# A change to a kernel

A Trainium2 kernel in raw Bass. Each change is traced through the code before it is run; then its result is given, and at the end why.

## The inputs

From the reference program:

~~~python
D_MODEL = 2048
BATCH = 1
SEQ = 256
DEPTH = 2
GRID_W = 64
CTX_LEN = 256
HD = 64
H_A = 8
D_A = H_A * HD
H_B = 12
HKV_B = 4
D_B = H_B * HD
KV_B = HKV_B * HD
H_C = 6
NOPE_C = 128
ROPE_DIM = 64
QK_C = NOPE_C + ROPE_DIM
V_C = 128
D_C = H_C * V_C
Q_LORA = 768
KV_LORA = 512
D_MIX = D_A + D_B + D_C
N_IN = 3 * D_A + D_B + 2 * KV_B + Q_LORA + KV_LORA + ROPE_DIM + D_MIX
NA_ROWS = 8
NA_COLS = 16
SW_WINDOW = 128
SW_BLOCK = 128
Q_BLOCK = 128
ROPE_BASE = 10000.0
ADA_SCALE = 0.5
EPS = 1e-6
NEG_INF = -1e30
DEPTH_2 = 1
N_META = 16
POOL_WIDTH = D_MODEL
POOL_WINDOWS = (2, 4, 8, 16)
N_POOL_GROUPS = len(POOL_WINDOWS)
POOL_GROUP = POOL_WIDTH // N_POOL_GROUPS
CONV_WIDTH = D_MODEL
CONV_K = 3
N_BRANCHES = 2
FFN_HIDDEN = ((8 * D_MODEL // 3 + 255) // 256) * 256
IN_PROJ_WIDTH = POOL_WIDTH + 3 * CONV_WIDTH + N_BRANCHES * D_MODEL
_drawn_inputs = setup_inputs
def setup_inputs(seed=0):
    out = dict(first_inputs(seed))
    for name, value in second_inputs(seed + 1).items():
        if name != "x":
            out[name + "_2"] = value
    return out
def setup_inputs(seed=0):
    import zlib
    import numpy as np
    out = dict(_drawn_inputs(seed))
    spreads = {}
    factors = {'norm_w': 8.0,
     'b_ada': 8.0,
     'qn_a': 8.0,
     'kn_a': 8.0,
     'rpb_a': 8.0,
     'qn_b': 8.0,
     'kn_b': 8.0,
     'sink_b': 8.0,
     'qa_norm': 8.0,
     'kva_norm': 8.0,
     'w_qb': 3.327,
     'qn_c': 8.0,
     'kn_c': 8.0,
     'norm_mix_g_2': 2.993,
     'b_gate_2': 8.0,
     'pool_scale_2': 47.021,
     'norm_ffn_g_2': 20.173,
     'norm_final_g_2': 7.772}
    for name, (base, spread) in spreads.items():
        noise = np.random.default_rng([zlib.crc32(name.encode()), seed]).standard_normal(out[name].shape)
        drawn = base * np.exp(spread * noise) if base else spread * noise
        out[name] = __import__('jax').numpy.asarray(drawn.astype(out[name].dtype))
    for name, factor in factors.items():
        out[name] = (out[name] * factor).astype(out[name].dtype)
    return out
~~~

## The kernel

This version passes the check below. Parts that the changes do not touch are left out, as marked.

~~~python
import concourse.bass as bass
import numpy as np
from concourse import mybir
F32 = mybir.dt.float32
F32R = mybir.dt.float32r
ALU = mybir.AluOpType
ACT = mybir.ActivationFunctionType
AXX = mybir.AxisListType.X
P = 128
D = 2048
DT = D // P
L = 256
DEPTH = 2
# ... lines 14 to 26 left out
NEG = -1e30
BIG = 3e38
CH = 1024
RAW = 4
# ... lines 31 to 37 stand in the diff
UNITS = (("B", 0), ("B", 1), ("C", 0), ("B", 2), ("B", 3), ("C", 1), ("B", 4), ("B", 5), ("A", 0), ("C", 2), ("A", 1),
         ("A", 2), ("A", 3))
def rows_of(kind, tile):
    return {"A": [tile], "B": [4 + tile], "C": [10 + 2 * tile, 11 + 2 * tile]}[kind]
Y_ORDER = [y for unit in UNITS for y in rows_of(*unit)]
def table(fields):
    at, out = 0, {}
# ... lines 45 to 48 left out
CONST, NCONST = table([
    ("ident", P), ("fold", HD), ("band", 5 * P), ("cols", GRID_W), ("cos", 2 * HD), ("sin", 2 * HD), ("mean", 1), ("sum4", 2),
    ("eps", 1)])
PARAM, NPARAM = table([
    ("b_ada", 2 * 48), ("norm_w", 2 * DT), ("qn_a", 2), ("kn_a", 2), ("qn_b", 2), ("kn_b", 2),
# ... lines 54 to 56 left out
class Sig:
    known = False
    def __init__(self, nc, name, step=1):
        self.sem, self.step, self.n, self.table = nc.alloc_semaphore(name), step, 0, {}
    def up(self, *keys):
        self.n += self.step
        for k in keys:
            self.table[k if isinstance(k, tuple) else (k,)] = self.n
        return self.sem, self.step
    def at(self, *key):
        return self.sem, self.table[key] if Sig.known else 0
    def last(self):
        return self.sem, self.n
class Quiet:
    def then_inc(self, sem, step):
        return self
    def wait_ge(self, sem, n):
        return self
# ... lines 75 to 78 left out
class Group:
    def __init__(self, kind, layer, index, kt, width, cols, n, x, pieces, source, ready=None):
        self.kind, self.layer, self.index, self.kt, self.width, self.cols = kind, layer, index, kt, width, cols
        self.n, self.x, self.pieces, self.source, self.ready = n, x, pieces, source, ready
        self.kpc = CH // width
        self.nch = -(-kt // self.kpc)
        self.base = self.before = self.after = self.id = None
X_KINDS = ("ckv", "cq0", "cq1", "kvb", "qb", "ka", "qa", "va", "wqb", "wkvb")
def cols_of(a, n, step=HD):
    return [(c, c + step) for c in range(a, a + n, step)]
def layer_groups(l):
    qa, ka, va = 0, 512, 1024
    qb, kb, vb = 1536, 2304, 2560
    cq, ckv, kpe, z = 2816, 3584, 4096, 4160
    nq = L if l else 2 * L
    tq, tk = nq // P, 4
    hb = [(qb + h * HD, qb + h * HD + HD) for h in B_ORDER]
# ... lines 96 to 109 stand in the diff
    for i in range(3):
        second.append(Group("wkvb", l, i, 4, 512, cols_of(512 * i, 512), 512, "ckv", tk + 2, "w_kvb",
                            "ckv" if i == 0 else None))
    for i in range(4):
        third.append(Group("wout", l, i, DT, 512, [(512 * i, 512 * i + 512)], nq, "y", 4, "w_out",
                           "y" if i == 0 else None))
    return first, second, third
def tail_groups():
# ... lines 118 to 120 left out
    for g in range(4):
        mix.append(Group("u", None, g, DT, 512, span(512 * g), L + WINDOWS[g], "hn", 4, "w_in_2", "hn_mix" if g == 0 else None))
    for j in range(4):
        mix.append(Group("gc", None, j, DT, 512, span(2 * D + 512 * j), L + 2, "hn", 1, "w_in_2"))
        if j == 0:
            for g in range(4):
                mix.append(Group("ya", None, g, 4, 512, [(0, 512)], L, "pooled", 1, "pool_w_2", "pooled"))
        mix.append(Group("v", None, j, DT, 512, span(3 * D + 512 * j), L + 2, "hn", 1, "w_in_2"))
        mix.append(Group("gb", None, j, DT, 512, span(D + 512 * j), L, "latent", 4, "w_in_2"))
    for j in range(4):
        mix.append(Group("ga", None, j, DT, 512, span(4 * D + 512 * j), L, "latent", 4, "w_in_2"))
        mix.append(Group("gbr", None, j, DT, 512, span(5 * D + 512 * j), L, "latent", 1, "w_in_2"))
        mix.append(Group("mix", None, j, DT, 512, span(512 * j), L, "conv", 4, "conv_out_w_2",
                         "conv" if j == 0 else None))
    for j in range(4):
        mix.append(Group("wo", None, j, DT, 512, span(512 * j), L, "mixed", 4, "w_o_2", "mixed" if j == 0 else None))
    for g in range(FT // 2):
        ffn.append(Group("ffn", None, g, DT, 512, [(256 * g, 256 * g + 256), (FFN + 256 * g, FFN + 256 * g + 256)], L,
# ... lines 139 to 144 left out
        self.kind, self.tile = UNITS[unit]
        self.layer, self.s, self.unit, self.stream, self.qt = layer, s, unit, stream, qt
        self.nk = 256 if stream else 512
        self.k0 = 256 if stream else 0
# ... lines 149 to 157 left out
class Plan:
    def __init__(self):
        self.steps, self.splits, self.groups, self.loads = [], [], [], []
        self.pending, self.turn, self.owner = [], 0, {0: None, 4: None}
        self.queue, self.at, self.left = [], 0, {}
    def add(self, *step):
        self.steps.append(step)
    def split(self):
        if self.at < len(self.queue):
            g, c = self.queue[self.at]
            self.at += 1
            m = len(self.splits)
            self.splits.append((g, c, len(self.loads)))
            self.loads.append((g, c))
            self.add("split", m)
    def enqueue(self, groups):
        for g in groups:
            g.id, g.m0 = len(self.groups), len(self.queue)
            self.groups.append(g)
            self.queue += [(g, c) for c in range(g.nch)]
    def gemm(self, groups):
        for _ in self.chunks(groups):
            pass
    def chunks(self, groups, made_before=0):
        for g in groups:
            g.base = 4 * self.turn
            self.turn ^= 1
            g.before, self.owner[g.base] = self.owner[g.base], g
        for g, after in zip(groups, groups[1:] + [None]):
            g.after, g.starts = None, True
            done = 0
            waiting, self.pending = self.pending, []
            made = made_before if g is groups[0] else 0
            for c in range(g.nch):
                if g.ready in ("h", "hn_mix", "hn_ffn", "cq", "y"):
# ... lines 193 to 199 stand in the diff
                    self.split()
                if c == g.nch - 1 and after is not None and done == len(waiting):
                    g.after = after
                self.add("chunk", g, c)
                if g.kind in ("wout", "wo", "down") and g.index == 2 and c == 0:
                    self.add("sqrt_table")
                upto = -(-(c + 1) * len(waiting) // g.nch)
                for p in waiting[done:upto]:
                    self.add("evac", *p)
                done = upto
                yield c
            self.pending = [(g, p) for p in range(g.pieces)]
        for g in groups:
            if g.after is not None:
                g.after.starts = False
    def flush(self):
        for p in self.pending:
            self.add("evac", *p)
        self.pending = []
    def ada(self, g, c):
        self.add("ada", g, c, len(self.loads))
        self.loads.append(("ada", g, c))
def make_plan():
    pl = Plan()
    every = []
    layers = [layer_groups(l) for l in range(DEPTH)]
    mix, ffn = tail_groups()
    for first, second, third in layers:
        every += first + second + third
# ... lines 229 to 245 stand in the diff
            pl.add("ada_turn", full.pop())
    def ada_some(n):
        for _ in range(n):
# ... lines 249 to 259 stand in the diff
        pl.add("barrier", ("gemm", l))
        pl.left[l] = pl.owner
        pl.turn, pl.owner = 0, {0: None, 4: None}
        slots = slots_of(l)
        for s in range(len(slots)):
            if s:
                pl.add("score", l, slots, s)
            ada_turn()
            if s < len(ADA_PACE[l]):
                ada_some(ADA_PACE[l][s])
# ... lines 270 to 272 left out
            if s >= len(slots) - 3:
                pl.add("make", third[0], s - len(slots) + 3)
        chunks = pl.chunks(third, 3)
        for s in range(len(slots), len(slots) + 4):
            pl.add("att", l, slots, s)
            next(chunks)
# ... lines 279 to 284 stand in the diff
    pl.flush()
    pl.add("ffn")
    pl.gemm(ffn)
# ... lines 288 to 290 left out
def build(nc, d):
    pl = make_plan()
# ... lines 293 to 298 left out
    a_ev, v_ev, p_ev, e_ev = sig("a_ev"), sig("v_ev"), sig("p_ev"), sig("e_ev")
# ... lines 300 to 314 left out
        at = place[0]
# ... lines 316 to 323 left out
    param = own("param", [P, NPARAM])
    ada = own("ada", [P, 2 * 48, 2])
    amul = own("amul", [P, DT, 2])
# ... lines 327 to 343 left out
    HF = sb("hi_f", [P, DT, 512], F32, block)
# ... lines 345 to 354 left out
    SC = sb("scr", [P, 12, 512], F32, s_at)
# ... lines 356 to 379 left out
    SCALED = sb("scaled", [P, DT, L], F32, hn_at + 4 * N2 * 4)
    CV = sb("cv", [P, 4, N2 + 2], F32, block + 5 * NB)
    PS = nc.alloc_psum_tensor("ps", [P, 8, 512], F32)
# ... lines 383 to 413 left out
    def parts(g, k):
# ... lines 415 to 418 left out
        if g.x == "ckv":
# ... lines 420 to 427 left out
    def p_of(t, h):
        if t.s % 3 < 2:
            return PB[:, t.s % 3, h, 0:t.nk]
        return whi_f[:, idle_split[t.layer] % RING, 512 * h:512 * h + t.nk]
    idle_split = [next(g.m0 + LEAD for g in pl.groups if g.kind == "wout" and g.layer == l) for l in range(DEPTH)]
    def pt_of(t, h):
        if t.stream:
            return PTC[:, h, :, :]
        if t.layer and t.unit % 2:
# ... lines 437 to 446 stand in the diff
    def norm_tiles(l):
        return {"qa": (T_QA, wq[:, 4 * l:4 * l + 1]), "ka": (T_KA, Pm("kn_a", l)),
                "qb": (T_QB, wq[:, 4 * l + 1:4 * l + 2]), "cq1": (T_QB + 4, wq[:, 4 * l + 1:4 * l + 2]),
# ... lines 450 to 452 left out
    def squares_of(tag):
        if tag == "x":
            return SC[:, 5, :], [SC[:, 6, :], SC[:, 7, :]], 512, 5, DT
        if tag == 0:
            return SC[:, 5, :], [SC[:, 6, :], SC[:, 7, :]], 512, 3, DT - 4
# ... lines 458 to 468 left out
    def sync_engine(SP):
        SP.dma_start(param[:, :], d["param"]).then_inc(*param_in.up("in"))
        for n, what in enumerate(pl.loads):
            s = n % RAW
            if n >= RAW:
                was = pl.loads[n - RAW]
                if was[0] == "ada":
# ... lines 476 to 478 left out
            width = CH
            if what[0] != "ada":
                g, c = what
                width = min(g.kpc, g.kt - c * g.kpc) * g.width
            SP.dma_start(raw[:, s, 0:width], d["stream"][n][:, 0:width]).then_inc(*raw_in[s].up(n))
# ... lines 484 to 487 left out
            SP.wait_ge(*out_out[j].at("out"))
    def tensor_engine(PE):
        def ada_chunk(g, c, n):
# ... lines 491 to 496 stand in the diff
                PE.wait_ge(*v_ev.at("ada", g - 2 if g < ADA_FIRST else g - 1))
            for j in range(2):
                k = 2 * c + j
                t = 32 * (k % 4)
                mm = PE.matmul(PS[t:t + 32, ada_bank(g), :], cond[:, k, :], raw[:, n % RAW, 512 * j:512 * j + 512],
                               start=k < 4, stop=k >= 12, tile_position=(0, t))
            mm.then_inc(*ada_used.up((g, c)))
        def ada_turn(g):
            PE.wait_ge(*a_ev.at("arow", g))
            for m in range(4):
                mm = PE.matmul(PS[:, ada_bank(g), 2 * m:2 * m + 2], arow_of(g)[:, m * P:(m + 1) * P], C("sum4"),
                               start=True, stop=True)
            mm.then_inc(*e_ev.up(("ada", g)))
        def mean(tag, buf, first, last, *keys):
            n, bank = squares_of(tag)[2:4]
            for t, a, w in token_tiles(n):
                mm = PE.matmul(PS[0:w, bank, t:t + 1], buf[:, a:a + w], C("mean"), start=first and t == 0, stop=last,
# ... lines 514 to 522 left out
        def ready(g, k):
# ... lines 524 to 527 left out
            elif g.ready == "ckv":
# ... lines 529 to 539 left out
        def banks_left(g):
            for e in drains[g.kind]:
                PE.wait_ge(*{"a": a_ev, "v": v_ev, "p": p_ev}[e].at("free", g.id))
# ... lines 543 to 548 stand in the diff
            PE.wait_ge(*lo.at(g.id, c))
            if c == 0 and g.starts:
                banks_free(g)
            if c == 0 and g.kind == "wout" and g.index < 2:
                attention_left(g.layer, g.index)
            ks = range(c * g.kpc, min(g.kt, (c + 1) * g.kpc))
            for j, k in enumerate(ks):
                ready(g, k)
                if k == g.kt - 1 and g.after is not None:
                    banks_free(g.after)
                w0 = j * g.width
                xh, xl = parts(g, k)
                if g.kind in X_KINDS:
                    wh, wl = whi[:, s, w0:w0 + g.width], wlo[:, s, w0:w0 + g.width]
                    for t in range(g.n // P):
                        o = PS[:, g.base + t, 0:g.width]
                        xt = slice(P * t, P * t + P)
# ... lines 566 to 568 left out
                else:
                    for t in range(g.width // P):
                        o = PS[:, g.base + t, 0:g.n]
                        w = slice(w0 + t * P, w0 + t * P + P)
# ... lines 573 to 580 left out
        def evac(g, p):
# ... lines 582 to 589 left out
            elif g.kind in X_KINDS and g.kind != "va":
# ... lines 591 to 597 left out
                PE.wait_ge(*v_ev.at("made", *key))
# ... lines 599 to 610 left out
            elif g.kind in ("wout", "wo", "down"):
                tag = {"wout": l, "wo": "wo", "down": "down"}[g.kind]
                k = 4 * g.index + p
                acc, bufs, _, bank, npool = squares_of(tag)
# ... lines 615 to 623 left out
        def attention_left(l, half):
            slots = slots_of(l)
            last = len(slots) - 1
            if half == 0:
                PE.wait_ge(*maxed.at(l, last, 1))
            else:
                PE.wait_ge(*v_copied.at(l, last))
                PE.wait_ge(*a_copied.at(l, last))
                PE.wait_ge(*y_made.at(l, slots[last].unit, slots[last].stream))
                PE.wait_ge(*v_ev.at("ada", 19 if l == 0 else 23))
        def score(l, slots, s):
# ... lines 635 to 641 left out
            qs, ks = slice(t.q0, t.q0 + P), slice(t.k0, t.k0 + t.nk)
# ... lines 643 to 680 left out
        def att(l, slots, s):
            if s >= 4 and slots[s - 4].ends_stream:
                values(l, slots, s - 4)
            if 2 <= s < len(slots) + 2:
                t = slots[s - 2]
                for h in range(2):
# ... lines 687 to 689 left out
                    for kt in range(t.nk // P):
                        mm = PE.transpose(PS[:, 4 + h, kt * P:kt * P + P], p_of(t, h)[:, kt * P:kt * P + P], ident)
                    mm.then_inc(*turned.up((l, s - 2, h)))
        for st in pl.steps:
            if st[0] == "ada":
                ada_chunk(*st[1:])
            elif st[0] == "ada_turn":
                ada_turn(st[1])
            elif st[0] == "chunk":
                chunk(*st[1:])
            elif st[0] == "evac":
                evac(*st[1:])
# ... lines 702 to 705 left out
            elif st[0] == "mean":
                PE.wait_ge(*p_ev.at("sq", "x", DT - 1))
                PE.wait_ge(*const_in.at("in"))
# ... lines 709 to 719 stand in the diff
                PE.wait_ge(*v_ev.at("rstd", tag))
            elif st[0] == "final":
                rstd_rows("down")
# ... lines 723 to 729 left out
    def barrier(eng, name, at):
        for s in by_engine[name]:
            s.table["bar", at] = s.n
        for other, sigs in by_engine.items():
            if other != name and eng is not None:
# ... lines 735 to 740 left out
    first_last = [next(g for g in pl.groups if g.kind == "va" and g.layer == l) for l in range(DEPTH)]
    def scalar_engine(AC):
        def split(m):
            g, c, n = pl.splits[m]
            s, r = m % RING, n % RAW
            width = min(g.kpc, g.kt - c * g.kpc) * g.width
            AC.wait_ge(*raw_in[r].at(n))
            if m in idle_split:
                l = idle_split.index(m)
                AC.wait_ge(*turned.at(l, max(t.s for t in slots_of(l) if t.s % 3 == 2), 1))
            if m >= RING:
                was = pl.splits[m - RING]
                AC.wait_ge(*used.at(was[0].id, was[1]))
            AC.activation(whi[:, s, 0:width], raw[:, r, 0:width], ACT.Copy).then_inc(*hi.up((g.id, c)))
        def ada_row(g):
            AC.wait_ge(*ada_used.at(g, 7))
            if g:
                AC.wait_ge(*e_ev.at("ada", g - 1))
            AC.activation(arow_of(g), PS[:, ada_bank(g), :], ACT.Copy).then_inc(*a_ev.up(("arow", g)))
        def square(tag, k):
            acc, bufs, n, _, npool = squares_of(tag)
# ... lines 762 to 780 left out
        def make_h(l, k):
# ... lines 782 to 789 left out
            AC.wait_ge(*a_ev.last())
            if k == 0 and l:
                AC.wait_ge(*used.at("done", layer_last[l - 1].id))
            AC.activation(HH[:, k, :], SC[:, 3 + i, :], ACT.Copy).then_inc(*a_ev.up(("h", l, k)))
# ... lines 794 to 797 left out
        def evac(g, p):
# ... lines 799 to 801 left out
            if g.kind == "z":
# ... lines 803 to 805 left out
                AC.activation(SC[:, 8 + p, 0:g.n], PS[:, g.base + p, 0:g.n], ACT.Silu).then_inc(
# ... lines 807 to 870 left out
        def kpe(g, p):
            l = g.layer
            if p == 0:
                AC.activation(SC[:, 7, :], PS[:, g.base, :], ACT.Copy).then_inc(*a_ev.up(("kpt", l)))
                AC.wait_ge(*e_ev.at("kpt", l))
            t = p
            AC.activation(SC[:, 5, t * HD:(t + 1) * HD], PS[:, g.base, t * P:t * P + HD], ACT.Copy).then_inc(
# ... lines 878 to 882 left out
        def heads(g, p):
            l, nt = g.layer, g.n // P
            if p < nt:
# ... lines 886 to 905 left out
                elif g.kind == "wkvb":
# ... lines 907 to 910 left out
                    AC.activation(VC[:, t, 2 * P * g.index:2 * P * g.index + 2 * P].rearrange("p (h c) -> p h c", c=P),
                                  v[:, :, P:256], ACT.Copy, scale=rq[:, t, 2:3]).then_inc(*a_ev.up(("read", *key)))
                else:
                    AC.activation(sq, src, ACT.Square).then_inc(*a_ev.up(("sqh", *key), ("read", *key)))
                if g.kind not in ("ckv", "cq0"):
# ... lines 916 to 919 left out
                    AC.activation(ssq[:, j, 0:n], ssq[:, j, 0:n], ACT.Sqrt, bias=C("eps"), scale=1.0 / d_).then_inc(
# ... lines 921 to 958 left out
        def latent_roots(l):
            AC.wait_ge(*v_ev.at("rq_sum", l))
            AC.activation(rq[:, :, 0], rq[:, :, 0], ACT.Sqrt, bias=C("eps"), scale=1.0 / Q_LORA)
            AC.activation(rq[:, :, 2], rq[:, :, 2], ACT.Sqrt, bias=C("eps"), scale=1.0 / KV_LORA).then_inc(
                *a_ev.up(("rq_root", l)))
        def make_cq(l, k):
# ... lines 965 to 969 left out
            AC.activation(cq_parts(k)[0][:, 0:n], T[:, T_CQ + k, 0:n], ACT.Copy, scale=Pm("qa_norm", 6 * l + k)).then_inc(
                *a_ev.up(("cq", l, k)))
        def make_kv(l, k):
            AC.activation(ckv_parts(k)[0], T[:, T_CKV + k, :], ACT.Copy, scale=Pm("kva_norm", 4 * l + k)).then_inc(
                *a_ev.up(("ckv", l, k)))
        def make_y(l, j):
# ... lines 976 to 978 left out
            if j == DT - 1:
                AC.wait_ge(*e_ev.at("ada", 19 if l == 0 else 23))
            AC.wait_ge(*y_made.at(l, *unit_of(l, y)))
            AC.activation(HH[:, j, 0:n], y_rows(y)[:, 0:n], ACT.Copy).then_inc(*a_ev.up(("y_hi", l, j)))
        def score(l, slots, s):
            t = slots[s]
            st_ = stat[:, s % 4, :, :]
            for h in range(2):
                p_ = p_of(t, h)
                AC.wait_ge(*maxed.at(l, s, h))
                ins = AC.activation(p_, p_, ACT.Exp, bias=st_[:, 0, h:h + 1], scale=-1.0, accum_out=st_[:, 1, h:h + 1])
# ... lines 990 to 993 left out
        def att(l, slots, s):
            if 2 <= s < len(slots) + 2:
# ... lines 996 to 998 left out
                if prior is not None:
                    AC.wait_ge(*valued.at(l, prior, t.stream))
                AC.activation(pt_of(t, 1)[:, :, P * t.qt:P * t.qt + P],
                              PS[:, 5, 0:t.nk].rearrange("p (a b) -> p a b", b=P), ACT.Copy).then_inc(
                    *a_copied.up((l, s - 2)))
        for st in pl.steps:
            if st[0] == "start":
                AC.wait_ge(*param_in.at("in"))
                AC.wait_ge(*p_ev.at("cond0"))
                a0 = PARAM["cond"][0]
                AC.activation(cond[:, :, 0:2], param[:, a0:a0 + 2 * DT].rearrange("p (a b) -> p a b", b=2),
                              ACT.Silu).then_inc(*a_ev.up(("cond",)))
                AC.wait_ge(*const_in.at("in"))
                AC.wait_ge(*x_in.at("in"))
            elif st[0] == "split":
# ... lines 1014 to 1020 stand in the diff
            elif st[0] == "tail":
                root(1)
            elif st[0] == "ffn":
# ... lines 1024 to 1026 left out
            elif st[0] == "make":
# ... lines 1028 to 1040 left out
            elif st[0] == "evac":
                evac(*st[1:])
# ... lines 1043 to 1053 left out
    def unit_of(l, y):
        return next(u for u, unit in enumerate(UNITS) if y in rows_of(*unit)), 0 if l else 1
# ... lines 1056 to 1061 left out
    def vector_engine(VE):
        def mine(ins, *keys):
            return ins.then_inc(*v_ev.up(*keys))
        def split(m):
            g, c, n = pl.splits[m]
            s, r = m % RING, n % RAW
            width = min(g.kpc, g.kt - c * g.kpc) * g.width
            VE.wait_ge(*hi.at(g.id, c))
            if g.kind == "kpe":
                v = whi[:, s, 0:width].rearrange("p (a b) -> p a b", b=P)[:, :, HD:P]
                w_ = raw[:, r, 0:width].rearrange("p (a b) -> p a b", b=P)[:, :, HD:P]
                VE.tensor_tensor(v, w_, v.bitcast(F32), ALU.subtract).then_inc(*lo.up((g.id, c)))
                return
            VE.tensor_tensor(wlo[:, s, 0:width], raw[:, r, 0:width], whi[:, s, 0:width].bitcast(F32),
                             ALU.subtract).then_inc(*lo.up((g.id, c)))
        def ada_add(g):
# ... lines 1078 to 1086 stand in the diff
            n, bank = squares_of(tag)[2:4]
            VE.wait_ge(*a_ev.at("root", tag))
            full, rest = n // P, n % P
            ins = VE.reciprocal(ssq[:, 0, 0:full], ssq[:, 0, 0:full])
            if rest:
                ins = VE.reciprocal(ssq[0:rest, 0, full:full + 1], ssq[0:rest, 0, full:full + 1])
            ins.then_inc(*v_ev.up(("recip", tag)))
# ... lines 1094 to 1106 stand in the diff
            for t in range(2):
                c = slice(256 * t, 256 * t + 256)
                ins = VE.scalar_tensor_tensor(SC[:, 1 + k % 2, c], T[:, k, c], amul[:, k, t:t + 1], SC[:, 0, c],
# ... lines 1110 to 1118 stand in the diff
                *v_ev.up(("h", l, k)))
        def scaled_out(k):
            VE.tensor_scalar(SCALED[:, k, :], RES[:, k, META:], Pm("norm_final", k), None, ALU.mult).then_inc(*v_ev.up())
# ... lines 1122 to 1136 left out
        def evac(g, p):
# ... lines 1138 to 1142 left out
            elif g.kind == "wout":
# ... lines 1144 to 1146 left out
                for t in range(1 if l else 2):
                    c = slice(256 * t, 256 * t + 256)
# ... lines 1149 to 1152 left out
            elif g.kind in ("wo", "down"):
# ... lines 1154 to 1156 left out
                if g.kind == "down" and k < DT - 4:
                    VE.wait_ge(*v_ev.last())
                    scaled_out(k)
            elif g.kind == "u":
# ... lines 1161 to 1169 left out
                while step < w_:
# ... lines 1171 to 1174 left out
                    VE.wait_ge(*v_ev.last())
# ... lines 1176 to 1193 left out
            elif g.kind == "gb":
# ... lines 1195 to 1200 left out
                for tap in (1, 2):
                    VE.wait_ge(*v_ev.last())
                    VE.scalar_tensor_tensor(Y, CV[:, p, META - 2 + tap:N2 - 2 + tap], Pm("conv_w", DT * tap + k), Y,
                                            ALU.mult, ALU.add).then_inc(*v_ev.up())
                VE.wait_ge(*v_ev.last())
# ... lines 1206 to 1215 left out
            elif g.kind == "mix":
# ... lines 1217 to 1224 left out
                VE.wait_ge(*v_ev.last())
# ... lines 1226 to 1239 left out
        def heads(g, p):
            l, nt = g.layer, g.n // P
            if p < nt:
# ... lines 1243 to 1252 left out
                if g.kind in ("ckv", "cq0"):
                    VE.wait_ge(*a_ev.at("read", *key))
                    VE.tensor_copy(q, src).then_inc(*v_ev.up(("made", *key)))
                elif g.kind in heads_at:
# ... lines 1257 to 1264 left out
                    VE.wait_ge(*v_ev.last())
# ... lines 1266 to 1269 left out
                    if g.kind in rope_kind and lat:
# ... lines 1271 to 1273 left out
                        VE.wait_ge(*v_ev.last())
                        VE.tensor_tensor(q3, q3, r[:, 0:n * HD].rearrange("p (h c) -> p h c", c=HD), ALU.add).then_inc(
                            *v_ev.up(("made", *key)))
                else:
                    VE.wait_ge(*a_ev.at("sqh", *key))
                    if g.kind == "wqb":
# ... lines 1280 to 1283 left out
                        VE.wait_ge(*v_ev.last())
# ... lines 1285 to 1288 left out
                        VE.wait_ge(*v_ev.last())
                        VE.tensor_scalar(ssq[:, j, 2:4], ssq[:, j, 0:2], rq[:, t, 0:1], None, ALU.mult).then_inc(
                            *v_ev.up())
                        VE.wait_ge(*v_ev.last())
# ... lines 1293 to 1295 left out
                        if lat:
# ... lines 1297 to 1302 left out
                            VE.wait_ge(*v_ev.last())
# ... lines 1304 to 1310 left out
                    else:
                        VE.tensor_reduce(ssq[:, j, 0:2], sq[:, 0:256].rearrange("p (h c) -> p h c", c=P), AXX,
                                         ALU.add).then_inc(*v_ev.up())
                        VE.wait_ge(*v_ev.last())
# ... lines 1315 to 1318 left out
                        VE.wait_ge(*v_ev.last())
                        VE.tensor_scalar(ssq[:, j, 2:4], ssq[:, j, 0:2], rq[:, t, 2:3], None, ALU.mult).then_inc(
                            *v_ev.up())
                        VE.wait_ge(*v_ev.last())
# ... lines 1323 to 1339 left out
        def latent_norms(l):
# ... lines 1341 to 1344 left out
            VE.wait_ge(*v_ev.last())
            VE.tensor_tensor(rq[:, :, 1], rq[:, :, 0], rq[:, :, 0], ALU.mult).then_inc(*v_ev.up())
            VE.tensor_tensor(rq[:, :, 3], rq[:, :, 2], rq[:, :, 2], ALU.mult).then_inc(*v_ev.up())
            VE.wait_ge(*v_ev.last())
# ... lines 1349 to 1354 left out
        def make_kv(l, k):
            a, b = ckv_parts(k)
            VE.wait_ge(*a_ev.at("ckv", l, k))
# ... lines 1358 to 1366 left out
        def score(l, slots, s):
            t = slots[s]
            for h in range(2):
# ... lines 1370 to 1375 left out
                first = nsink[:, i:i + 1] if t.kind == "B" else BIG
                VE.tensor_tensor_reduce(p_of(t, h), PS[:, 2 * (s % 2) + h, 0:t.nk], mask_of(t, h), -1.0, first, ALU.add,
                                        ALU.min, stat[:, s % 4, 0, h:h + 1]).then_inc(*maxed.up((l, s, h)))
        def att(l, slots, s):
            if 1 <= s <= len(slots):
# ... lines 1381 to 1383 left out
                if t.kind == "B":
                    VE.tensor_tensor(st_[:, 1, :], st_[:, 1, :], st_[:, 3, :], ALU.add).then_inc(*v_ev.up())
                    VE.wait_ge(*v_ev.last())
                VE.reciprocal(st_[:, 2, :], st_[:, 1, :]).then_inc(*v_ev.up())
                VE.wait_ge(*v_ev.last())
# ... lines 1389 to 1391 left out
            if 2 <= s < len(slots) + 2:
# ... lines 1393 to 1395 left out
                if prior is not None:
                    VE.wait_ge(*valued.at(l, prior, t.stream))
                VE.tensor_copy(pt_of(t, 0)[:, :, P * t.qt:P * t.qt + P],
                               PS[:, 4, 0:t.nk].rearrange("p (a b) -> p a b", b=P)).then_inc(*v_copied.up((l, s - 2)))
            t = finished(slots, s)
            if t is not None:
                VE.wait_ge(*valued.at(l, t.unit, t.stream))
                ys = rows_of(t.kind, t.tile)
                n = slice(256 * t.stream, 256 * t.stream + 256) if t.kind == "C" else slice(0, L if l else 2 * L)
# ... lines 1405 to 1411 left out
        for st in pl.steps:
            if st[0] == "start":
                VE.wait_ge(*param_in.at("in"))
                for l in range(DEPTH):
                    for j, (name, scale) in enumerate((("qn_a", HD ** -0.5), ("qn_b", HD ** -0.5),
                                                       ("qn_n", QK_C ** -0.5), ("qn_r", QK_C ** -0.5))):
                        VE.tensor_scalar(wq[:, 4 * l + j:4 * l + j + 1], Pm(name, l), float(scale), None, ALU.mult)
                s0 = PARAM["sink"][0]
                VE.tensor_scalar(nsink[:, :], param[:, s0:s0 + 2 * H_B], -1.0, None, ALU.mult).then_inc(*v_ev.up(("wq",)))
                VE.wait_ge(*v_ev.last())
                VE.wait_ge(*const_in.at("in"))
            elif st[0] == "split":
                split(st[1])
# ... lines 1425 to 1431 stand in the diff
                rstd("wo", T2[:, 1, :])
            elif st[0] == "make":
                g, k = st[1:]
# ... lines 1435 to 1444 left out
            elif st[0] == "evac":
                evac(*st[1:])
# ... lines 1447 to 1454 left out
            elif st[0] == "final":
# ... lines 1456 to 1458 left out
                VE.wait_ge(*v_ev.last())
                rstd("down", T4[:, 1, :])
# ... lines 1461 to 1464 left out
    layer_last = [None] * DEPTH
# ... lines 1466 to 1468 left out
    def pool_engine(PO):
        def square(tag, k):
            acc, bufs, n, _, npool = squares_of(tag)
            if 1 <= k < npool:
                PO.wait_ge(*a_ev.at("sq", tag, k))
                if k > 1:
                    PO.wait_ge(*p_ev.last())
# ... lines 1476 to 1478 left out
        def make_rope(l):
# ... lines 1480 to 1483 left out
            PO.wait_ge(*p_ev.last())
            for kind, scale in ((0, HD ** -0.5), (2, QK_C ** -0.5)):
                v = rope[:, kind, :, :]
                PO.tensor_scalar(v, v, float(scale), None, ALU.mult).then_inc(*p_ev.up(("rope", l)))
            PO.wait_ge(*p_ev.last())
        def swap(dst, src, n, kind, t, *keys):
            w_ = rope[:, kind, 1, t * HD:(t + 1) * HD].rearrange("p (b c) -> p b c", c=32)
            PO.wait_ge(*p_ev.last())
# ... lines 1492 to 1522 left out
        def kpe(g, t):
# ... lines 1524 to 1532 left out
            PO.wait_ge(*p_ev.last())
# ... lines 1534 to 1545 left out
        def mask_bias(l, t):
            PO.wait_ge(*bias_in[t].at(l))
            v = bias[t][:, 0:8, :].rearrange("p a (b c) -> p (a b) c", c=GRID_W)
            PO.tensor_tensor(v, v, C("cols").unsqueeze(1).to_broadcast([P, 4 * H_A, GRID_W]), ALU.add).then_inc(
                *p_ev.up(("bias", l, t)))
        for st in pl.steps:
# ... lines 1552 to 1560 left out
            elif st[0] == "evac":
                g, p = st[1:]
                if g.kind == "z":
                    i = 4 * g.index + p
                    PO.wait_ge(*a_ev.at("z", g.layer, i))
                    PO.dma_start(d["z"][i][:, 0:g.n], SC[:, 8 + p, 0:g.n]).then_inc(*z_out[p].up((g.layer, g.index)))
# ... lines 1567 to 1588 left out
            elif st[0] == "attended":
                l, slots = st[1:]
                last = slots[-1]
                PO.wait_ge(*valued.at(l, last.unit, last.stream))
# ... lines 1593 to 1599 left out
                else:
                    PO.wait_ge(*y_made.at(l, last.unit, last.stream))
# ... lines 1602 to 1619 left out
def constants():
# ... lines 1621 to 1636 left out
    put("cols", np.where((kc >= start) & (kc < start + NA_COLS), 0.0, NEG).astype(np.float32))
# ... lines 1638 to 1646 left out
    put("mean", np.full((P, 1), 1 / D, np.float32))
# ... lines 1648 to 1653 left out
def pack(inputs):
# ... lines 1655 to 1657 left out
    y_rows = list(range(512)) + [512 + h * HD + e for h in B_ORDER for e in range(HD)] + list(range(1280, 2048))
    y_rows = [r for y in Y_ORDER for r in y_rows[y * P:y * P + P]]
    w_out = f["w_out"][:, y_rows, :]
# ... lines 1661 to 1668 stand in the diff
            if g.layer is not None:
                w = w[g.layer]
            if g.source == "pool_w_2":
                w = w[g.index]
            k0, nk, cols, width = c * g.kpc, min(g.kpc, g.kt - c * g.kpc), g.cols, g.width
        blk = w[k0 * P:(k0 + nk) * P].reshape(nk, P, -1)
        dst = stream[n, :, :nk * width].reshape(P, nk, width)
        at = 0
        for a, b in cols:
# ... lines 1678 to 1680 left out
    def put(name, v):
        a, b = PARAM[name]
        par[:, a:b] = v
    def cols(v):
        return v.reshape(-1, P).T
    put("b_ada", cols(f["b_ada"]))
    put("norm_w", cols(f["norm_w"]))
    for n in ("qn_a", "kn_a", "qn_b", "kn_b"):
        put(n, np.tile(f[n].T, (2, 1)))
    put("qa_norm", cols(f["qa_norm"]))
    put("kva_norm", cols(f["kva_norm"]))
# ... lines 1692 to 1697 left out
    put("norm_mix", cols(f["norm_mix_g_2"]))
# ... lines 1699 to 1739 left out
~~~

## The check

Each version is built for the chip and then run in the instruction-level simulator with its race detector on. The run must end, and the outputs must be finite and agree with the reference within bounds. A version can fail by a data race, a semaphore race, a deadlock, NaN or inf, wrong values, a read of memory that it has not written, or a refusal by the build. The simulator fills memory that was never written with NaN and refuses most reads of bytes that still belong to an earlier tile.

## Change 1, to the kernel above

~~~diff
--- before.py
+++ after.py
@@ -31,7 +31,9 @@
 RING = 3
 LEAD = 2
 ADA_FIRST = 8
-ADA_PACE = ([8, 0] + [4, 2, 2, 0] * 11, [8, 0] + [2, 2, 2, 2, 0, 0] * 3)
+ADA_ORDER = [0, 4, 1, 5, 2, 6, 3, 7] + list(range(8, 24))
+ADA_BETWEEN = 20
+ADA_PACE = ([8, 0] + [4, 2, 2, 0] * 11, [8, 0] + [2, 2, 2, 2, 0, 0] * 2)
 B_ORDER = [h for g in (0, 6) for a in range(g, g + 3) for h in (a, a + 3)]
 T_QB, T_KB, T_VB, T_QA, T_KA, T_VA, T_CQ, T_CKV = 0, 6, 8, 10, 14, 18, 22, 28
 T_QN = 22
@@ -96,14 +98,16 @@
     zc = cols_of(z, 512) + [(z + 512 + h * HD, z + 512 + h * HD + HD) for h in B_ORDER] + cols_of(z + 1280, 768)
     first, second, third = [], [], []
     for i in range(4):
-        first.append(Group("z", l, i, DT, 512, zc[8 * i:8 * i + 8], nq, "h", 4, "w_in", "h" if i == 0 else None))
+        first.append(Group("z", l, i, DT, 512, zc[8 * i:8 * i + 8], nq, "h", 4, "w_in", "h" if i == 0 and l == 0 else None))
     first.append(Group("kpe", l, 0, DT, P, [(kpe, kpe + HD)] * 2, 512, "h", 4, "w_in"))
     for kind, cols, tt in (("ckv", cols_of(ckv, 512), tk), ("cq0", cols_of(cq, 512), tq),
                            ("cq1", cols_of(cq + 512, 256) + hb[8:], tq),
                            ("kvb", cols_of(kb, 256) + cols_of(vb, 256), tk), ("qb", hb[:8], tq),
                            ("ka", cols_of(ka, 512), tk), ("qa", cols_of(qa, 512), tq),
                            ("va", cols_of(va, 512), tk)):
-        first.append(Group(kind, l, 0, DT, 512, cols, P * tt, "h", tt + 2, "w_in"))
+        first.append(Group(kind, l, 0, DT, 512, cols, P * tt, "h", tt + 2, "w_in", "h" if l and kind == "ckv" else None))
+    if l:
+        first.insert(0, first.pop(5))
     for i in range(3):
         c = [(h * QK_C + a, h * QK_C + a + HD) for h in (2 * i, 2 * i + 1) for a in range(0, QK_C, HD)]
         second.append(Group("wqb", l, i, 6, 384, c, nq, "cq", tq + 2, "w_qb", "cq" if i == 0 else None))
@@ -193,7 +197,7 @@
                     upto = min(g.kt, 2 * c + 4)
                     for k in range(made, upto):
                         self.add("make", g, k)
-                    made = upto
+                    made = max(made, upto)
                 if g.kind == "wqb" and (g.index == 1 or g.index == 2 and c == 0):
                     self.add("make_kv", g.layer, 3 * (g.index - 1) + c)
                 while len(self.splits) < g.m0 + c + 1 + LEAD and self.at < len(self.queue):
@@ -229,17 +233,32 @@
     every += mix + ffn
     pl.enqueue(every)
     pl.add("start")
-    for g in range(ADA_FIRST):
+    opening = layers[0][0]
+    chunks = pl.chunks(opening, DT)
+    for i in range(ADA_FIRST):
         for c in range(8):
-            pl.ada(g, c)
-            if c == 3 and g:
-                pl.add("ada_turn", g - 1)
-            if c % 4 == 3:
-                pl.add("square", "x", (g * 8 + c) // 4)
-    pl.add("mean", "x")
+            pl.ada(i, c)
+            if c == 7:
+                pl.add("ada_row", i)
+            if i < 2:
+                pl.add("square", "x", 8 * i + c)
+            if i == 2 and c == 2:
+                pl.add("mean", "x")
+                pl.add("layer", 0)
+            if c == 3 and i:
+                pl.add("ada_turn", i - 1)
+                if i % 2 == 0:
+                    pl.add("scale", 0, i // 2 - 1)
+            if c >= 4 and i and i % 2 == 0:
+                pl.add("make", opening[0], 2 * i - 4 + c - 4)
+            if i % 2 and i > 1 and (c == 1 or c == 5 and i < 7):
+                next(chunks)
     pl.add("ada_turn", ADA_FIRST - 1)
-    for _ in range(LEAD):
-        pl.split()
+    pl.add("scale", 0, 3)
+    for k in range(12, DT):
+        pl.add("make", opening[0], k)
+    for _ in chunks:
+        pass
     nada, full = [ADA_FIRST * 8], []
     def ada_turn():
         if full:
@@ -249,11 +268,21 @@
             g, c = divmod(nada[0], 8)
             pl.ada(g, c)
             nada[0] += 1
-            if c == 7:
+            if c == 7 and g != ADA_BETWEEN:
+                pl.add("ada_row", g)
                 full.append(g)
     for l, (first, second, third) in enumerate(layers):
-        pl.add("layer", l)
-        pl.gemm(first)
+        if l:
+            pl.add("layer", l)
+            ada_some(4)
+            pl.add("scale", l, None)
+            chunks = pl.chunks(first)
+            next(chunks)
+            pl.add("ada_row", ADA_BETWEEN)
+            next(chunks)
+            pl.add("ada_turn", ADA_BETWEEN)
+            for _ in chunks:
+                pass
         pl.add("rq", l)
         pl.gemm(second)
         pl.flush()
@@ -279,6 +308,11 @@
         pl.add("attended", l, slots)
         for _ in chunks:
             pass
+        if l == 0:
+            for n, p in zip((2, 1, 1, 0), pl.pending):
+                pl.add("evac", *p)
+                ada_some(n)
+            pl.pending = []
         pl.flush()
     pl.add("tail")
     pl.gemm(mix)
@@ -437,10 +471,10 @@
             return T[:, T_QA:T_QA + 4, 256:512] if h else T[:, T_QB:T_QB + 4, 256:512]
         return PT0[:, h, :, :]
     def arow_of(g):
-        return SC[:, 11, :] if g < ADA_FIRST else HF[:, 15, :]
-    ada_opens = {8: 0, 20: 1}
+        return SC[:, 11, :] if g < ADA_FIRST or g == ADA_BETWEEN else HF[:, 15, :]
+    ada_opens = {8: 0, 21: 1}
     def ada_bank(g):
-        return 6 + g % 2 if g < ADA_FIRST else 7
+        return 6 + g % 2 if g < ADA_FIRST else 4 if g == ADA_BETWEEN else 7
     drains = {"z": "a", "kpe": "a", "ckv": "av", "cq0": "av", "cq1": "av", "kvb": "av", "qb": "av", "ka": "av",
               "qa": "av", "va": "a", "wqb": "av", "wkvb": "av", "wout": "v", "u": "a", "gc": "a", "ya": "v", "v": "v",
               "gb": "v", "ga": "a", "gbr": "a", "mix": "v", "wo": "v", "ffn": "av", "down": "v"}
@@ -491,6 +525,8 @@
             PE.wait_ge(*raw_in[n % RAW].at(n))
             if g == 0 and c == 0:
                 PE.wait_ge(*a_ev.at("cond"))
+            if c == 0 and g == ADA_BETWEEN:
+                PE.wait_ge(*v_ev.at("x", 0, 12))
             if c == 0 and g in ada_opens:
                 banks_left(pl.left[ada_opens[g]][4])
             if c == 0 and g >= (2 if g < ADA_FIRST else ADA_FIRST + 1):
@@ -543,6 +579,11 @@
         def banks_free(g):
             if g.before is not None:
                 banks_left(g.before)
+            if g is pl.groups[1]:
+                PE.wait_ge(*v_ev.at("ada", ADA_FIRST - 1))
+                PE.wait_ge(*v_ev.at("rstd", "x"))
+            if g.before is layer_last[0]:
+                PE.wait_ge(*v_ev.at("ada", ADA_BETWEEN))
         def chunk(g, c):
             m = g.m0 + c
             s = m % RING
@@ -709,11 +750,8 @@
                 mean("x", squares_of("x")[0], True, True, ("msq", "x", DT - 1))
             elif st[0] == "layer":
                 rstd_rows("x" if st[1] == 0 else 0)
-                if st[1] == 0:
-                    PE.wait_ge(*v_ev.at("ada", ADA_FIRST - 1))
-                    PE.wait_ge(*v_ev.at("rstd", "x"))
-                else:
-                    PE.wait_ge(*v_ev.at("rstd", 0))
+            elif st[0] == "scale" and st[1] == 1:
+                PE.wait_ge(*v_ev.at("rstd", 0))
             elif st[0] in ("tail", "ffn"):
                 tag = 1 if st[0] == "tail" else "wo"
                 rstd_rows(tag)
@@ -1014,7 +1052,7 @@
                 split(st[1])
             elif st[0] == "square":
                 square("x", st[2])
-            elif st[0] == "ada" and st[2] == 7:
+            elif st[0] == "ada_row":
                 ada_row(st[1])
             elif st[0] == "layer":
                 root("x" if st[1] == 0 else 0)
@@ -1078,9 +1116,10 @@
             VE.wait_ge(*e_ev.at("ada", g))
             if g == 0:
                 VE.wait_ge(*param_in.at("in"))
-            a0 = PARAM["b_ada"][0] + 4 * g
+            m = 4 * ADA_ORDER[g]
+            a0 = PARAM["b_ada"][0] + m
             for t in range(2):
-                ins = VE.tensor_tensor(ada[:, 4 * g:4 * g + 4, t], PS[:, ada_bank(g), t:8:2], param[:, a0:a0 + 4],
+                ins = VE.tensor_tensor(ada[:, m:m + 4, t], PS[:, ada_bank(g), t:8:2], param[:, a0:a0 + 4],
                                        ALU.add)
             ins.then_inc(*v_ev.up(("ada", g)))
         def rstd(tag, dst):
@@ -1094,13 +1133,14 @@
             VE.wait_ge(*e_ev.at("rows", tag))
             VE.tensor_copy(dst[:, 0:n], PS[:, bank, 0:n]).then_inc(*v_ev.up(("rstd", tag)))
             VE.wait_ge(*v_ev.last())
-        def layer_scale(l):
-            nw = param[:, PARAM["norm_w"][0] + DT * l:PARAM["norm_w"][0] + DT * (l + 1)]
-            VE.wait_ge(*v_ev.at("ada", 7 if l == 0 else 19))
+        def layer_scale(l, pair):
+            VE.wait_ge(*v_ev.at("ada", 2 * pair + 1 if l == 0 else 19))
+            ks = slice(4 * pair, 4 * pair + 4) if l == 0 else slice(0, DT)
+            m, n = 48 * l + DT, PARAM["norm_w"][0] + DT * l
             for t in range(2):
-                VE.scalar_tensor_tensor(amul[:, :, t], ada[:, 48 * l + DT:48 * l + 2 * DT, t], 1.0, nw, ALU.add,
-                                        ALU.mult).then_inc(*v_ev.up(("amul", l)))
-            rstd("x" if l == 0 else 0, SC[:, 0, :])
+                VE.scalar_tensor_tensor(amul[:, ks, t], ada[:, m + ks.start:m + ks.stop, t], 1.0,
+                                        param[:, n + ks.start:n + ks.stop], ALU.add, ALU.mult).then_inc(*v_ev.up())
+            VE.wait_ge(*v_ev.last())
         def scaled(l, k):
             if k >= 2:
                 VE.wait_ge(*a_ev.at("hb", l, k - 2))
@@ -1110,9 +1150,10 @@
                                               ALU.mult, ALU.mult)
             ins.then_inc(*v_ev.up(("xs", l, k)))
         def make_h(l, k):
-            if k == 0:
-                scaled(l, 0)
-            if k + 1 < DT:
+            alone = 4 if l == 0 else DT
+            if k % alone == 0:
+                scaled(l, k)
+            if (k + 1) % alone:
                 scaled(l, k + 1)
             VE.wait_ge(*a_ev.at("h", l, k))
             VE.tensor_tensor(HL[:, k, :], SC[:, 3 + k % 2, :], HH[:, k, :].bitcast(F32), ALU.subtract).then_inc(
@@ -1425,7 +1466,9 @@
             elif st[0] == "ada_turn":
                 ada_add(st[1])
             elif st[0] == "layer":
-                layer_scale(st[1])
+                rstd("x" if st[1] == 0 else 0, SC[:, 0, :])
+            elif st[0] == "scale":
+                layer_scale(*st[1:])
             elif st[0] == "tail":
                 rstd(1, T2[:, 1, :])
             elif st[0] == "ffn":
@@ -1661,8 +1704,9 @@
     for n, what in enumerate(loads):
         if what[0] == "ada":
             g, c = what[1:]
-            w = f["w_ada"][g // 12]
-            k0, nk, cols, width = 2 * c, 2, [(g % 12 * 512, g % 12 * 512 + 512)], 512
+            a = ADA_ORDER[g]
+            w = f["w_ada"][a // 12]
+            k0, nk, cols, width = 2 * c, 2, [(a % 12 * 512, a % 12 * 512 + 512)], 512
         else:
             g, c = what
             w = w_out if g.source == "w_out" else f[g.source]
~~~

### Trace

1. The hunks in order:
- `ADA_ORDER`, `ADA_BETWEEN = 20`, and one block fewer in layer 1's pace.
- Layer 1 takes `ckv` first, and it now carries `ready == "h"`.
- `made = max(made, upto)`.
- The opening interleaves ada chunks, makes and z0 chunks. `ada_row` becomes its own step.
- Layer 1's opening contains half of ada group 20, its row and its turn. The end of layer 0 contains the other half.
- `arow_of(20)` is SC[11], `ada_bank(20)` is bank 4, and `ada_opens` moves from 20 to 21.
- PE gains a wait on `("x",0,12)` and waits in `banks_free`. The `layer` waits move.
- VE `ada_add`, `layer_scale` and `make_h` are re-indexed, and `pack` uses the same permutation.

2. Does every ada column still get its own weights? Position g holds a = ADA_ORDER[g]. `pack` takes columns `a % 12 * 512` of layer `a // 12`, and `ada_add` writes `ada[:, 4a:4a+4]` with bias from 4a. Position 1 is a=4: rows 16..19, the first scale rows. Position 7 is a=7: rows 28..31. Pair p consists of positions 2p and 2p+1, giving shift rows 4p..4p+3 and scale rows 16+4p..19+4p. `layer_scale(0, p)` waits for `("ada", 2p+1)` and reads exactly those scale rows. This matches.

3. Is every ada chunk issued once? The opening does 64. Layer 0's pace is 8 + 8*11 = 96, reaching 160 and ending group 19. The boundary does 2+1+1+0 = 4 and then 4, reaching 168, which is group 20. Layer 1's pace is 8 + 8*2 = 24, reaching 192. Group 20 skips `full` and has an explicit row and turn. Group 21 completes at s=0, 22 at s=5 and 23 at s=11, with turns at the following slots. No group is lost.

4. Are the opening makes in time for the chunks? At i=2, c=4..7 the makes are 0..3; i=4 gives 4..7, i=6 gives 8..11, and 12..15 follow the loop. Chunks run at (3,1), (3,5), (5,1), (5,5) and (7,1): chunk 0 reads k=0,1, chunk 3 reads 6,7, and chunk 4 reads 8,9. The remaining three come after k=15. `chunks(opening, DT)` starts `made` at 16, and `max` keeps it there, so no make repeats. All are in time.

5. Can `make_h` read an h input never scaled? With alone=4, k=0 scales 0 and 1, k=1 scales 2, k=2 scales 3, k=3 scales none. k=4 scales 4 and 5, after waits on `hb` 2 and `hb` 3, which AC has already issued in earlier makes. k=15 scales none. In layer 1 alone=16: k=0 scales 0 and 1, k=14 scales 15. Pair 1's `scale` comes at (4,3), before make 4 at (4,4). For layer 1 `4 * pair` with None sits in the branch not taken. `layer_scale` closes with `v_ev.last()`, which is needed because the Trainium skill's VectorE page says a same-engine read after write is not made safe by the drain. AC's shift read follows an `xs` count above the ada count. Ordered.

6. Does the opening deadlock? i=2, c=0 waits on `("ada", 0)`, whose turn is at (1,3). `ada_row(i)` waits on turn i-1, at (i,3), before (i,7). Squares 0..15 end at (1,7); mean is at (2,2). The first `next(chunks)` issues splits 0,1,2; split 3 stands before chunk 1 and waits for used chunk 0, already issued. RAW loads follow plan order, so the four-deep raw ring waits only on earlier consumers. No cycle shows.

7. Do the moved PE waits leave banks exposed? z0 has base 0, banks 0..3. The x mean and rows use bank 5, ada uses 6 and 7. z1 has base 4, and `banks_free(z1)` waits on `("ada", 7)` and `("rstd","x")`. It is called at z0's k=15, since `after` is set with no pending pieces. Both VE increments come from earlier steps. SC[11] is arow in the opening and z evac p=3 later: z0's last matmul stands after that ada 7 wait, and its evac after the matmul. Closed through the chain.

8. Boundary banks: after the barrier the turn resets, so wout0..3 have bases 0,4,0,4. Group 20 goes to bank 4, wout3's piece 0, k=12. Is that bank drained? PE waits on `v_ev.at("x", 0, 12)` at c=0, placed after evac p=0 in the plan. The increment line is left out; the key fits k = 4*3+0. The other pieces are in banks 5..7 and tag 0's statistics in bank 3, so neither meets bank 4.

9. Layer 1: ckv has base 0 with before = wout2, and z0 base 4 with before = wout3. Bank 3 must have been read by `rstd(0)` first; PE waits on it at the `scale` step, before ckv's chunk 0. z0's `banks_free` is reached at ckv's k=15 and adds `("ada", 20)` when before is `layer_last[0]`. The assignment of `layer_last` is left out; its use before overwriting HH with layer 1's h agrees with wout3. Turn 20 follows chunk 1 of 8, so VE reaches it before that wait. No cycle.

10. Is SC[11] free for arow 20? The old HF[15] place would meet h. z0 of layer 1 writes SC[11] at evac p=3, after its matmuls, which waited for ada 20, which followed PE's read of the row. On the earlier side, layer 0's z DMA out of SC[11] lies before the gemm barrier and the attention phase; the exact waits are left out. Makes use SC 0..4 and squares 5..7, so those stay apart.

11. Does moving ckv break its consumers? Its evac now falls in z0's chunks, after all 16 makes, and writes T rows 28..31, while `scaled` reads T rows 0..15. The kpe base becomes 4, and the printed kpe lines use `g.base`. Scratch waits in `heads` and the make dispatch are partly left out; nothing printed ties ckv to a preceding kpe.

12. A removed key: `("amul", l)` no longer exists. No printed line waits on it; AC's printed wait chain goes through later VE counts.

13. Attention: group 21 now opens bank 7 with `banks_left(pl.left[1][4])` and waits on ada 20. `attention_left` waits on ada 23, whose turn is at s=12 of layer 1. In order.

14. The riskiest new access is group 20's matmul into bank 4 between wout3's evacuation and z0; it is closed by `v_ev.at("x", 0, 12)` in front and `v_ev.at("ada", ADA_BETWEEN)` behind. The remaining doubt is in unprinted waits around ckv's new position. The forecast is a pass.

Verdict before the run: it passes the check (chance of passing: 77 in 100).

### Result

The version passed the check. It also gave the right result on a Trainium2 chip.

## Why change 1 passed

A near version read memory that it had not written, or went out of bounds:

~~~text
RuntimeError: Attempt to read data for sbuf tensor sb_amul_52 (id: 9) accessed memory that's uninitialized
~~~

From that version to this one:

~~~diff
--- before.py
+++ after.py
@@ -198,5 +198,5 @@
                     for k in range(made, upto):
                         self.add("make", g, k)
-                    made = upto
+                    made = max(made, upto)
                 if g.kind == "wqb" and (g.index == 1 or g.index == 2 and c == 0):
                     self.add("make_kv", g.layer, 3 * (g.index - 1) + c)
~~~

The easiest break is a chunk step that re-issues `make` for a k already planned or not yet ready.

The new opening adds its own makes and calls `pl.chunks(opening, DT)`, so `made` starts at 16. z0 has `g.ready == "h"`, and chunk 0 computes `upto = min(g.kt, 2 * c + 4)` = 4. `range(16, 4)` is empty. `made = max(made, upto)` keeps 16, so later chunks add nothing either.

In the near version `made = upto` drops it to 4. At i=3, c=5, chunk 1 has upto = 6 and adds makes 4 and 5. `make_h` for k=4 in layer 0 calls `scaled(l, 4)`, which reads `amul[:, k, t:t + 1]`. Only `("scale", 0, 0)` has been planned by then, so `amul` holds k=0..3. Pair 1 is written at i=4, c=3. Vector queue order puts that write later, so the read meets unwritten bytes. The message names `sb_amul_52` and uninitialized memory. It gives no k, so k=4 is the likely one.

The code's plan order decides this, with the checker's rule against reading unwritten memory. In the old kernel `made = upto` was harmless: its printed callers started at 0, or at 3 for `third`, below the first upto of 4. The chip run also gave the right result.

The trace in hindsight. Step 4 decided it: `made` starts at 16 and `max` keeps it there, "so no make repeats". Step 5 supplied the other half, placing pair 1's `scale` at (4,3) before make 4. Recounted: 64+96+4+4+24 = 192 chunks, and five z0 chunks inside the loop with three after. Step 14 ranked bank 4 as riskiest, while the near run shows the make count was the fragile place. Steps 8, 9, 10 and 11 leaned partly on left-out lines: the `("x", 0, 12)` increment, the `layer_last` assignment, the z output waits and the scratch waits around ckv. The pass settles these as far as the simulator checks, and the chip run gave correct output. Removing any of those waits was not run.

To carry over. When a plan starts issuing production steps by hand ahead of a generator that also issues them, run the generator's progress counter from its new starting value, and check that it cannot fall back and re-issue a step before its inputs are written.
